# A change to a kernel

A Trainium2 kernel in Tile. Each change is traced through the code before it is run; then its result is given, and at the end why.

## The inputs

From the reference program:

~~~python
D_MODEL = 1024
BATCH = 1
SEQ = 1024
DEPTH = 1
N_META = 16
HGRN_HEAD_V = 128
HGRN_WIDTH = D_MODEL // 2
HGRN_HEADS = HGRN_WIDTH // HGRN_HEAD_V
HGRN_EXPAND = 128
HGRN_KDIM = HGRN_HEADS * HGRN_EXPAND
CHUNK = 64
POOL_WINDOWS = (2, 4, 8, 16)
POOL_GROUPS = len(POOL_WINDOWS)
POOL_WIDTH = D_MODEL // 2
POOL_GROUP_DIM = POOL_WIDTH // POOL_GROUPS
D_FF = 2816
CONV_WIDTH = 3
EPS = 1e-6
LOG_FLOOR = 1e-30
SPLITS = (HGRN_KDIM, HGRN_KDIM, HGRN_WIDTH, HGRN_WIDTH, POOL_WIDTH, D_MODEL, D_MODEL)
IN_COLS = sum(SPLITS)
kernel_name = "hybrid_hgrn2_pool_convffn_trunk"
_drawn_inputs = setup_inputs
def setup_inputs(seed: int = 0) -> dict:
    key = jax.random.key(seed)
    ks = jax.random.split(key, 24)
    nrm = lambda k, shape, s: jax.random.normal(k, shape, jnp.float32) * s
    gain = lambda k, shape: 1.0 + nrm(k, shape, 0.05)
    return {
        "x": nrm(ks[0], (BATCH, SEQ, D_MODEL), 1.0),
        "meta_tokens": nrm(ks[1], (N_META, D_MODEL), 1.0),
        "mix_norm_pre": gain(ks[2], (DEPTH, D_MODEL)),
        "mix_norm_post": gain(ks[3], (DEPTH, D_MODEL)),
        "w_in": nrm(ks[4], (DEPTH, D_MODEL, IN_COLS), D_MODEL ** -0.5),
        "hgrn_lower_bounds": nrm(ks[5], (DEPTH, HGRN_KDIM), 0.5),
        "hgrn_out_norm": gain(ks[6], (DEPTH, HGRN_WIDTH)),
        "w_branch_hgrn": nrm(ks[7], (DEPTH, HGRN_WIDTH, D_MODEL), HGRN_WIDTH ** -0.5),
        "pool_proj": nrm(ks[8], (DEPTH, POOL_GROUPS, POOL_GROUP_DIM, POOL_GROUP_DIM), POOL_GROUP_DIM ** -0.5),
        "pool_scale": gain(ks[9], (DEPTH, POOL_WIDTH)),
        "w_branch_pool": nrm(ks[10], (DEPTH, POOL_WIDTH, D_MODEL), POOL_WIDTH ** -0.5),
        "w_out": nrm(ks[11], (DEPTH, D_MODEL, D_MODEL), D_MODEL ** -0.5),
        "ffn_norm_pre": gain(ks[12], (DEPTH, D_MODEL)),
        "ffn_norm_post": gain(ks[13], (DEPTH, D_MODEL)),
        "ffn_w_gate": nrm(ks[14], (DEPTH, D_MODEL, D_FF), D_MODEL ** -0.5),
        "ffn_w_up": nrm(ks[15], (DEPTH, D_MODEL, D_FF), D_MODEL ** -0.5),
        "ffn_conv_w": nrm(ks[16], (DEPTH, CONV_WIDTH, D_FF), CONV_WIDTH ** -0.5),
        "ffn_conv_b": nrm(ks[17], (DEPTH, D_FF), 0.02),
        "ffn_w_down": nrm(ks[18], (DEPTH, D_FF, D_MODEL), D_FF ** -0.5),
    }
def setup_inputs(seed=0):
    import zlib
    import numpy as np
    out = dict(_drawn_inputs(seed))
    spreads = {}
    factors = {'ffn_conv_b': 4.908}
    for name, (base, spread) in spreads.items():
        noise = np.random.default_rng([zlib.crc32(name.encode()), seed]).standard_normal(out[name].shape)
        drawn = base * np.exp(spread * noise) if base else spread * noise
        out[name] = __import__('jax').numpy.asarray(drawn.astype(out[name].dtype))
    for name, factor in factors.items():
        out[name] = (out[name] * factor).astype(out[name].dtype)
    return out
~~~

## The kernel

This version passes the check below. Parts that the changes do not touch are left out, as marked.

~~~python
from contextlib import ExitStack
import concourse.bass as bass
import concourse.tile as tile
from concourse import mybir
from concourse.masks import make_identity
from concourse._compat import with_exitstack
F32 = mybir.dt.float32
F32R = mybir.dt.float32r
U8 = mybir.dt.uint8
AF = mybir.ActivationFunctionType
ALU = mybir.AluOpType
P = 128
D = 1024
SEQ = 1024
NM = 16
L = SEQ + NM
# ... lines 17 to 19 left out
TQ = L - T0
# ... lines 21 to 25 left out
SEAM = (("W", "W", "W", "W", "W", "W", "0.take", "1.take 0.add W 0.square m.join 0.norm 1.add 1.square 1.norm"),
        ("", "0.feat | W 1.load", "W 1.feat m.joined m.take", "W m.add m.square", "W m.norm", "W", "m.feat 2.take 2.add", "2.square 3.take 2.norm 3.add", "W 3.square 4.take 3.norm 4.add 4.square 4.norm"),
        ("2.load", "W 2.feat", "W", "3.feat W quarters", "4.feat W 4.sums 4.t2 4.neg", "W 4.t1 4.b22",
         "5.take 4.d3 5.add 4.t3", "5.square 6.take 5.norm 6.add 4.t4", ""))
SEAM4 = ("6.square 5.feat 7.take 6.norm 7.add", "7.square 5.sums 7.norm", "6.feat 5.t2 5.neg 6.sums", "", "7.feat 6.t2 6.neg 7.sums", "7.t2 5.t1 6.t1", "", "7.neg 7.t1 5.b22", "6.b22 5.d3 6.d3 7.b22", "5.t3 7.d3 6.t3 7.t3 5.t4 6.t4 7.t4")
HEADS = 4
NCH = 8
FF = 2816
KF = FF // P
POOL_WINDOWS = (2, 4, 8, 16)
EPS = 1e-6
LOG_FLOOR = 1e-30
# ... lines 38 to 43 stand in the diff
HP = 528
HO = 16 - HALO
EARLY = 4
# ... lines 47 to 54 stand in the diff
U0 = LP - L
NRAW = 3
ZA = 4
AHEAD = 3
ORDER = ("p1 p1 p1 p1 h0 F2 p1 h0 p1 h0 p1 Qa2 p1 p1 p1 p1 p1 h0 h0 c2 h1 w1 Qb2 h0 w0 Fa3 h1 h0 h2 h0 h0 h2 w4 h1 "
         "h0 h1 h1 h2 l0 Fb3 w4 c3 h1 h0 Q3 h0 h2 h2 h1 h3 h1 w4 l1 h2 h2 l2 l3 h1 h1 w2 h3 BB0 h2 h2 h3 h2 w5 BB1 "
         "h3 h1 BB2 h3 BB3 w5 h1 h3 BB4 h3 h2 BB5 w3 sa1 h3 h3 h3 sa0 h2 BB6 h3 h1 w5 h2 BB7 sa2 w5 h3 sa3 BA1 BA5 "
         "BA6 BA2 BA4 h3 BA0 BA3 BA7")
POOLED = ("e1k.0 e1k.3 kdsub.2 lk32.1 lk4.1 lq32.1 lq64.3 lq8.0 osg.2 wBA2 wBA6 wBA7 wBB2 wF0 wF3 wPP2 wPV0 wPV1 "
# ... lines 64 to 70 stand in the diff
CH_ALL = [(0, 348), (348, 346), (694, 346)]
CH_Q = [(0, CW), (CW, CW), (2 * CW, CW)]
@with_exitstack
def trunk_kernel(ctx: ExitStack, tc: tile.TileContext, x, meta_tokens, mix_norm_pre,
                 mix_norm_post, w_in, hgrn_lower_bounds, hgrn_out_norm, w_branch_hgrn,
                 pool_proj, pool_scale, w_branch_pool, w_out, ffn_norm_pre, ffn_norm_post,
                 ffn_w_gate, ffn_w_up, ffn_conv_w, ffn_conv_b, ffn_w_down, out):
    nc = tc.nc
    act, dve, pool_e, pe = nc.scalar, nc.vector, nc.gpsimd, nc.tensor
    cnt = [0]
    const = ctx.enter_context(tc.tile_pool(name="const", bufs=1))
    upool = ctx.enter_context(tc.tile_pool(name="upool", bufs=2))
    wst = ctx.enter_context(tc.tile_pool(name="wst", bufs=3))
    PSUM = bass.MemoryType.PSUM
    stage = {}
    def open_pool(key, bufs, space=bass.MemoryType.SB):
        stage[key] = ExitStack()
        cnt[0] += 1
        stage[key, "p"] = stage[key].enter_context(
            tc.tile_pool(name=f"{key}{cnt[0]}", bufs=bufs, space=space, reuse_waits="tile"))
# ... lines 91 to 97 left out
    def slot(n, dtype=F32, name="s"):
        return stage["fm", "p"].tile([P, n], dtype, tag="fm", name=nm(name), padded_shape=[P, LP])
    def ubig(dtype, name, n=KD * LP):
        return upool.tile([P, n], dtype, tag="u", name=nm(name), padded_shape=[P, KD * LP])
    def bank(name="ps"):
        return stage["ps", "p"].tile([P, 512], F32, tag="ps", name=nm(name))
# ... lines 104 to 109 left out
        return wst.tile([P, 1024], F32, tag="wraw", name=nm("wraw"), bufs=NRAW)
    def small(shape, name, tag, bufs=4):
        return sm.tile(shape, F32, tag=tag, name=nm(name), bufs=bufs)
    def rr(a):
        return a.bitcast(F32)
    open_pool("fm", FM_SLOTS)
    stage["sm"] = ExitStack()
    sm = stage["sm"].enter_context(tc.tile_pool(name="sm", bufs=4))
    open_pool("ps", 8, PSUM)
    eps_t = const.tile([P, 1], F32, name="eps_t")
    dve.memset(eps_t, EPS)
    act.activation(small([P, 1], "std", "ns"), eps_t, AF.Sqrt)
    ident = const.tile([P, P], F32, name="ident")
    make_identity(nc, ident)
    ones = const.tile([P, P], F32, name="ones")
    pool_e.memset(ones, 1.0)
    onesr = const.tile([P, P], F32R, name="onesr")
# ... lines 127 to 130 left out
    def wsplit(src, n_k, n_c, eng=dve):
        raw = wst.tile([P, n_k * n_c], F32, tag="wraw", name=nm("wraw"), bufs=NRAW, padded_shape=[P, 1024])
        nc.sync.dma_start(raw.rearrange("p (k c) -> p k c", k=n_k), src)
        hi = wst.tile([P, n_k * n_c], F32R, tag="whi", name=nm("whi"), padded_shape=[P, 1024])
        lo = wst.tile([P, n_k * n_c], F32R, tag="wlo", name=nm("wlo"), padded_shape=[P, 1024])
        act.copy(hi, raw)
        eng.tensor_tensor(lo, raw, rr(hi), ALU.subtract)
        return [(hi.rearrange("p (k c) -> p k c", k=n_k), lo.rearrange("p (k c) -> p k c", k=n_k))]
    def wsplit2(*srcs):
        raw, (hi, lo) = wraw_tile(), (wst.tile([P, 1024], F32R, tag=t, name=nm(t)) for t in ("whi", "wlo"))
# ... lines 141 to 143 left out
        act.copy(hi, raw)
# ... lines 145 to 162 left out
        pe.matmul(ps, ahi, bhi, start=first, stop=False)
        pe.matmul(ps, ahi, blo, start=False, stop=False)
        pe.matmul(ps, alo, bhi, start=False, stop=last)
# ... lines 166 to 169 left out
    def proj_parts(w, col, n_k, xs, chunks, ws=None, name="pj", by_bank=0):
        if ws is None:
            ws, = wsplit(wblock(w, 0, n_k, col, P), n_k, P)
        whi, wlo = ws
        banks = [bank(name) for _ in chunks]
# ... lines 175 to 184 left out
        for (lo, n), ps in zip(chunks, banks):
# ... lines 186 to 188 left out
    class Strassen:
# ... lines 190 to 203 left out
        def ahead(self, n):
            while len(self.got) < min(len(self.seq), self.at + n):
# ... lines 206 to 215 left out
                    self.hi = wst.tile([P, 1024], F32R, tag="whi", name=nm("whi"))
# ... lines 217 to 220 left out
                act.copy(hi, src)
                (pool_e if 4 <= i < 2 * self.early else dve).tensor_tensor(lo, src, rr(hi), ALU.subtract)
# ... lines 223 to 229 left out
        def load_unit(self, u):
# ... lines 231 to 241 left out
            sa, sb = slot(1024, name="swa"), slot(1024, name="swb")
            s1, s2, s3, s4 = (t[:, i * 512 : (i + 1) * 512].rearrange("p (k c) -> p k c", k=4)
                              for t in (sa, sb) for i in range(2))
            pool_e.tensor_tensor(s1, a21, a22, ALU.add)
            pool_e.tensor_tensor(s2, s1, a11, ALU.subtract)
            pool_e.tensor_tensor(s3, a11, a21, ALU.subtract)
            pool_e.tensor_tensor(s4, a12, s2, ALU.subtract)
# ... lines 249 to 255 left out
        def product(self, u, p, onto=None):
# ... lines 257 to 264 left out
            for k in range(4):
                xh, xl = (self.bq[q + h][k * len(self.bq[q + h]) // 4] for h in "hl")
                kk = k % xh.shape[1]
                xh, xl = xh[:, kk, :], xl[:, kk, :]
# ... lines 269 to 293 left out
        def half(self, key, i, n, name):
            if key not in self.halves:
                self.halves[key] = slot(LP, name=name)
            return self.halves[key][:, i * LP // 2 : i * LP // 2 + n]
# ... lines 298 to 303 left out
        def first(self, u):
# ... lines 305 to 307 left out
            return (lambda: act.copy(self.p1s[u], self.product(u, "P1")),
# ... lines 309 to 338 left out
        def finish(self, at=0):
# ... lines 340 to 350 left out
    def parts(q, d, bq):
        n = 4 // len(bq[q])
        return [(slice(i * n, (i + 1) * n), t[:, :, d]) for i, t in enumerate(bq[q])]
    def put(q, src, d, eng, bq=None):
        for (ks, hi), (_, lo) in zip(parts(q + "h", d, bq or fq), parts(q + "l", d, bq or fq)):
            act.copy(hi, src[:, ks])
            eng.tensor_tensor(lo, src[:, ks], rr(hi), ALU.subtract)
# ... lines 358 to 363 left out
    def norm_steps(row, rows, gbc):
# ... lines 365 to 369 left out
        for j in range(2):
            n = slice(j * 512, (j + 1) * 512)
            dve.scalar_tensor_tensor(un[:rows, n], row[:rows, n], rstd[:rows], gbc[:rows, n], ALU.mult, ALU.mult)
# ... lines 373 to 375 left out
    def feature_steps(un, rows, uhi, ulo, t_at, more=None):
        for j in range(2):
            pt = bank("pt")
# ... lines 379 to 383 left out
            act.copy(h, src)
# ... lines 385 to 396 left out
    row_tiles = [(0, NM)] + [(NM + P * i, P) for i in range(NCH)]
# ... lines 398 to 414 left out
    NPR = 4 * KF + 3 * HEADS
    for at, n, src in ((0, 3 * KF, ffn_conv_w[0].rearrange("j (f p) -> (j f) p", p=P)),
                       (3 * KF, KF, ffn_conv_b[0].rearrange("(f p) -> f p", p=P)),
                       (4 * KF, HEADS, hgrn_lower_bounds[0].rearrange("(h p) -> h p", p=P)),
                       (4 * KF + HEADS, HEADS, hgrn_out_norm[0].rearrange("(h p) -> h p", p=P)),
                       (4 * KF + 2 * HEADS, HEADS, pool_scale[0].rearrange("(h p) -> h p", p=P))):
        nc.sync.dma_start(prow[at : at + n], src)
    par = const.tile([P, NPR], F32, name="par")
    cvw = par[:, : 3 * KF].rearrange("p (j f) -> p j f", j=3)
    cvb = par[:, 3 * KF : 4 * KF]
    lbt, ong, psc = (par[:, 4 * KF + i * HEADS : 4 * KF + (i + 1) * HEADS] for i in range(3))
    lb = const.tile([P, HEADS], F32, name="lb")
    oml = const.tile([P, HEADS], F32, name="oml")
    lbu = const.tile([P, HEADS], F32, name="lbu")
    omlu = const.tile([P, HEADS], F32, name="omlu")
    def params():
        pt = bank("pp")
        pe.transpose(pt[:, :NPR], prow[:NPR], ident[:NPR, :NPR])
        dve.tensor_copy(par, pt[:, :NPR])
        act.activation(onesr, ones, AF.Copy, scale=1.0 / P)
        gam = const.tile([P, HEADS], F32, name="gam")
        gsum = const.tile([P, HEADS], F32, name="gsum")
# ... lines 437 to 439 left out
        dve.tensor_tensor(gam, gam, gsum, ALU.mult)
        dve.tensor_tensor(lb, gam, gam, ALU.subtract)
        dve.tensor_scalar(lb, lb, 0.0, 1.0, ALU.max, ALU.min)
        dve.tensor_scalar(oml, lb, -1.0, 1.0, ALU.mult, ALU.add)
        dve.tensor_scalar(lbu, lb, LUP, None, ALU.mult)
        dve.tensor_scalar(omlu, oml, LUP, None, ALU.mult)
    junk_bank = bank("pj")
    def warm(n):
        for _ in range(n):
            pe.matmul(junk_bank[:, :P], ones, ident, start=True, stop=True)
    wi = []
    def split_wi(raw):
        if len(wi) < 3:
            hi, lo = (wst.tile([P, 1024], F32R, tag=t, name=nm(t)) for t in ("whi", "wlo"))
        else:
            hi, lo = slot(1024, F32R, "wihi"), slot(1024, F32R, "wilo")
        act.copy(hi, raw)
        dve.tensor_tensor(lo, raw, rr(hi), ALU.subtract)
        wi.append((hi, lo))
    def v_mm(ps, t0, k):
        hi, lo = wi[k // 2]
        c = slice((k % 2) * 512, (k % 2) * 512 + 512)
# ... lines 462 to 467 left out
    def v_out(ps, t0):
        if t0 == 0:
            act.copy(vm_hl[: 2 * NM], ps[: 2 * NM, :])
            nc.sync.dma_start(vm_low[:NM], vm_hl[NM : 2 * NM])
        else:
            v = slot(512, name="v")
            act.copy(v, ps)
# ... lines 475 to 480 left out
    def sums_of(t0):
        a = slice(t0 - 512, t0 - 512 + P)
# ... lines 483 to 490 left out
    def v_feat(i):
        if i < len(vtiles):
            t0, rows = vtiles[i]
            to_features(uns[i], rows, uhi, ulo, t0, sums_of(t0) if t0 >= NM + 5 * P else None)
            if t0 == 0:
                act.copy(um[:, :, :NM], rr(uhi[:, :, :NM]))
                dve.tensor_copy(um[:, :, NM:], rr(ulo[:, :, :NM]))
    vd = dram.tile([NCH, P, 512], F32, name="vscr")
    vmd = dram.tile([NM, 512], F32, name="vmscr")
    um = slot(2 * NM * KD, F32R, "um").rearrange("p (k c) -> p k c", k=KD)
    vm_ = slot(D, name="vm")
# ... lines 502 to 508 stand in the diff
    pool_e.affine_select(out=mtmp, in_=mtmp, compare_op=ALU.is_ge, fill=0.0, base=0,
# ... lines 510 to 525 stand in the diff
        return uhi[:, k, lo : lo + n], ulo[:, k, lo : lo + n]
    def u_q(k, lo, n):
        return uhi[:, k, T0 + lo : T0 + lo + n], ulo[:, k, T0 + lo : T0 + lo + n]
    def blocks(t, lo, h):
        return t[:, lo:L].rearrange("p (b two h) -> p b two h", two=2, h=h)
    heads = [dict() for _ in range(HEADS)]
    def eng(op):
        return pool_e if op in POOLED else dve
    sgs = {}
    def post_sigmoids(pf):
        kk, f = slot(L, name="kk"), slot(L, name="f")
        for (lo, n), ps in zip(CH_ALL, pf):
            act.activation(f[:, lo : lo + n], ps[:, :n], AF.Sigmoid)
            act.activation(kk[:, lo : lo + n], ps[:, :n], AF.Sigmoid, scale=-1.0)
        return kk, f
    def post_f(h, pf):
        b, f2 = slot(L, name="b"), slot(L, name="f2")
        kk, f = post_sigmoids(pf)
        return lambda: all_of(chain_steps(h, kk, b, f, f2))
    def chain_steps(h, kk, b, f, f2):
        act.activation(f2, f, AF.Identity, scale=omlu[:, h : h + 1], bias=lbu[:, h : h + 1])
        act.activation(f, f, AF.Identity, scale=oml[:, h : h + 1], bias=lb[:, h : h + 1])
        yield
        dve.tensor_scalar(f2, f2, 1.0, LOG_FLOOR * LUP, ALU.min, ALU.max)
        dve.tensor_scalar(f, f, LSPLIT, None, ALU.max)
        yield
        act.activation(f2, f2, AF.Ln)
# ... lines 553 to 564 stand in the diff
        for (lo, n), ps in zip(CH_Q, pq):
            act.activation(q[:, T0 + lo : T0 + lo + n], ps[:, :n], AF.Copy, scale=oml[:, h : h + 1])
        heads[h]["q"] = q
    PARTS = ("kk", "q", "f") + LEVELS + ("qs", "kd")
    hd = dram.tile([2, len(PARTS), P, L], F32, name="hscr0")
    def hpart(z, h=0):
        return hd[h, PARTS.index(z)]
    def load_part(z, h=0):
        t = slot(L, name=f"r{z}")
        lo = T0 if z == "q" else NM if z in LEVELS or z == "qs" else 0
        nc.sync.dma_start(t[:, lo:], hpart(z, h)[:, lo:])
        return t
    def spill(o_, banks):
        kind, h = o_
        if kind == "Q":
            post_q(h, banks)
            nc.sync.dma_start(hpart("q", h)[:, T0:], heads[h].pop("q")[:, T0:L])
            return
        for z, t in zip(("kk", "f"), post_sigmoids(banks)):
            nc.sync.dma_start(hpart(z, h), t)
    def prepare(h):
        f = load_part("f", h)
        yield True
        kk, b, f2 = load_part("kk", h), slot(L, name="b"), slot(L, name="f2")
        for _ in chain_steps(h, kk, b, f, f2):
# ... lines 590 to 595 left out
        for _ in meta_in(h, em, b, kk):
            yield True
        for lv in LEVELS:
            d = slot(L, name="d")
            for _ in level_steps(h, lv, d, q, kk, b):
                yield True
            nc.sync.dma_start(hpart(lv, h)[:, NM:], d[:, NM:L])
        for z in ("qs", "kd"):
            t = slot(L, name=z)
            for _ in (qs_steps if z == "qs" else kd_steps)(h, t, q, kk, b):
                yield True
            lo = NM if z == "qs" else 0
            nc.sync.dma_start(hpart(z, h)[:, lo:], t[:, lo:L])
# ... lines 609 to 611 left out
        for _ in e1_steps(h, f, q, kk):
            yield True
        nc.sync.dma_start(hpart("q", h)[:, T0:], q[:, T0:L])
        nc.sync.dma_start(hpart("kk", h), kk)
    def meta_in(h, em, b, kk):
        def over(t):
            return t[:, :NM].rearrange("p (o t) -> p o t", o=1).to_broadcast([P, HALO, NM])
        e3 = em.rearrange("p (i t) -> p i t", i=HALO)
        last = b[:, T0:NM].rearrange("p (i o) -> p i o", o=1).to_broadcast([P, HALO, NM])
# ... lines 621 to 623 left out
        dve.tensor_tensor(e3, e3, over(kk), ALU.mult)
    def level_steps(h, lv, d, q, kk, b):
        nb = SEQ // (2 * lv)
        bb, db = blocks(b, NM, lv), blocks(d, NM, lv)
        mid = bb[:, :, 0, lv - 1 : lv]
        eng(f"sub{lv}.{h}").tensor_tensor(db.rearrange("p b two h -> p b (two h)"), bb.rearrange("p b two h -> p b (two h)"),
                          mid.to_broadcast([P, nb, 2 * lv]), ALU.subtract)
# ... lines 631 to 634 left out
        eng(f"lq{lv}.{h}").tensor_tensor(db[:, :, 1, :], db[:, :, 1, :], blocks(q, NM, lv)[:, :, 1, :], ALU.mult)
        eng(f"lk{lv}.{h}").tensor_tensor(db[:, :, 0, :], db[:, :, 0, :], blocks(kk, NM, lv)[:, :, 0, :], ALU.mult)
    def qs_steps(h, qs, q, kk, b):
        act.activation(qs[:, NM:], b[:, NM:], AF.Exp)
        yield
        ebl = heads[h]["ebl"] = small([P, NCH], "ebl", "ebl", 2)
        dve.tensor_copy(ebl.rearrange("p (c t) -> p c t", t=1),
                        qs[:, NM:L].rearrange("p (c t) -> p c t", t=P)[:, :, P - 1 : P])
        eng(f"qsmul.{h}").tensor_tensor(qs[:, NM:], qs[:, NM:], q[:, NM:], ALU.mult)
    def kd_steps(h, kd, q, kk, b):
        for t0, n, w in ((0, 1, NM), (NM, NCH, P)):
            bc = b[:, t0 : t0 + n * w].rearrange("p (c t) -> p c t", t=w)
            kc = kd[:, t0 : t0 + n * w].rearrange("p (c t) -> p c t", t=w)
            eng(f"kdsub.{h}").tensor_tensor(kc, bc[:, :, w - 1 : w].to_broadcast([P, n, w]), bc, ALU.subtract)
        yield
        act.activation(kd, kd, AF.Exp)
        eng(f"kdmul.{h}").tensor_tensor(kd, kd, kk, ALU.mult)
    def e1_steps(h, lf, q, kk):
        e1 = slot(SEQ, name="e1")
        lo2, q2, k2 = (t[:, NM:].rearrange("p (b two) -> p b two", two=2)[:, :, 1] for t in (lf, q, kk))
# ... lines 655 to 657 left out
        eng(f"e1q.{h}").tensor_tensor(q2, q2, e1[:, : SEQ // 2], ALU.mult)
        eng(f"e1k.{h}").tensor_tensor(k2, k2, e1[:, SEQ // 2 :], ALU.mult)
# ... lines 660 to 662 left out
    def head_steps(h):
        early = ("F", h) in FIRST_JOBS
        if not early:
            q, kk, b, lf = (heads[h][z] for z in ("q", "kk", "b", "f"))
        heads[h]["v"] = slot(NCH * P, name="vh")
        vmeta = small([NM, P], "vmeta", "vmt", 2)
        nc.sync.dma_start(vmeta, vmd[:, h * P : (h + 1) * P])
        nc.sync.dma_start(heads[h]["v"].rearrange("p (c v) -> p c v", c=NCH),
                          vd[:, :, h * P : (h + 1) * P].rearrange("c p v -> p c v"))
        sc = slot(NCH * P, name="sc")
        scm = small([NM, 2 * HALO], "scm", "scm", 2)
# ... lines 674 to 680 stand in the diff
                pe.matmul(pm[:NM, i * HALO : (i + 1) * HALO], em[:, i * NM : (i + 1) * NM], q[:, T0:NM], start=True,
                          stop=True)
            act.copy(scm, pm[:NM, : 2 * HALO])
        def level_in(lv):
            if early:
                return load_part(lv, h)
            d = slot(L, name="d")
            all_of(level_steps(h, lv, d, q, kk, b))
            return d
        def level_mm(lv, qk):
            ps = bank("sl")
            half = lv >= 32
            for c in range(NCH):
                t = NM + c * P
                if half:
                    for i in range(P // (2 * lv)):
                        s, n = t + 2 * lv * i, 2 * lv * i
# ... lines 698 to 705 stand in the diff
                copy = act.copy if f"lo{lv}.{h}" in ON_ACT else dve.tensor_copy
                o3 = sc.rearrange("p (c t) -> p c t", c=NCH)
                p3 = ps[:, : NCH * lv].rearrange("p (c h) -> p c h", c=NCH)
                for i in range(P // (2 * lv)):
                    n = 2 * lv * i
# ... lines 711 to 718 stand in the diff
        for pair in ((2, 4), (8, 16), (32, 64)):
            pend = [(lv, level_in(lv)) for lv in pair]
            if pair[0] == 2 and not early:
                all_of(meta_in(h, em, b, kk))
            yield
            if pair[0] == 2:
                meta_mm()
            for i, (lv, d) in enumerate(pend):
                level_out(lv, level_mm(lv, d))
                if i == 0:
                    yield
        if early:
            qs, kd, kk = (load_part(z, h) for z in ("qs", "kd", "kk"))
        else:
            qs, kd = slot(L, name="qs"), slot(L, name="kd")
            all_of(qs_steps(h, qs, q, kk, b))
            all_of(kd_steps(h, kd, q, kk, b))
            all_of(e1_steps(h, lf, q, kk))
        ebl = heads[h]["ebl"]
        yield
        kt = slot(NCH * P, name="kt")
        for j in range(2):
            pt = bank("pt")
            for i in range(4):
                t = NM + (4 * j + i) * P
                pe.transpose(pt[:, i * P : (i + 1) * P], kd[:, t : t + P], ident)
            act.copy(kt[:, j * 512 : (j + 1) * 512], pt)
        pm = bank("pt")
        pe.transpose(pm[:NM, :P], kd[:, :NM], ident)
# ... lines 748 to 761 stand in the diff
        pe.matmul(ps[:, :P], ktm, vmeta, start=True, stop=True)
        act.copy(st[:, :P], ps[:, :P])
        for j in range(2):
            ps = bank("ds")
            cs = [c for c in range(4 * j, 4 * j + 4) if c < NCH - 1]
            for c in cs:
                i = c - 4 * j
                pe.matmul(ps[:, i * P : (i + 1) * P], kt[:, c * P : (c + 1) * P], V(c, h), start=True, stop=True)
            for c in cs:
                i = c - 4 * j
                dve.scalar_tensor_tensor(st[:, (c + 1) * P : (c + 2) * P], st[:, c * P : (c + 1) * P],
                                         ebl[:, c : c + 1], ps[:, i * P : (i + 1) * P], ALU.mult, ALU.add)
# ... lines 774 to 777 left out
        pm = bank("po")
# ... lines 779 to 782 left out
        act.copy(o[:, :HALO], pm[:, : 2 * HALO : HALO + 1])
        for j in range(2):
            ps = bank("po")
            for i in range(4):
                c = 4 * j + i
                t = NM + c * P
                pe.matmul(ps[:, i * P : (i + 1) * P], V(c, h), sc[:, c * P : (c + 1) * P], start=True, stop=False)
                pe.matmul(ps[:, i * P : (i + 1) * P], st[:, c * P : (c + 1) * P], qs[:, t : t + P],
                          start=False, stop=True)
            act.copy(o[:, HALO + j * 512 : HALO + (j + 1) * 512], ps)
        act.activation(rs, o, AF.Square)
        rh, rl = split(rs, "r", eng(f"rsl.{h}"))
        yield
        for lo, n in CH_Q:
            ps = bank("ms")
# ... lines 798 to 801 left out
        dve.scalar_tensor_tensor(o, o, ong[:, h : h + 1], rs, ALU.mult, ALU.mult)
        eng(f"osg.{h}").tensor_tensor(o, o, sgs[h], ALU.mult)
        heads[h] = dict(o=o)
    ppw = []
    phi, plo = [None] * HEADS, [None] * HEADS
    vps = {}
    pd = dram.tile([HEADS, 2, P, TQ], F32, name="pscr")
    def pool_sums(g, vp):
        w = POOL_WINDOWS[g]
        s1 = slot(L, name="s1")
        s2 = slot(L, name="s2") if w > 2 else None
        cur, step = vp, 1
        bufs = [s1, s2]
        while step < w:
# ... lines 816 to 818 left out
            pool_e.tensor_tensor(nxt[:, a:L], cur[:, a:L], cur[:, a - step : L - step], ALU.add)
            cur, step = nxt, 2 * step
            yield True
        if w > T0 + 1:
            c1 = small([P, 1], "c1", "c1", 2)
            dve.tensor_reduce(c1, vp[:, 0 : T0 + 1], mybir.AxisListType.X, ALU.add)
            dve.tensor_scalar(cur[:, T0 : T0 + 1], c1, float(w) / (T0 + 1), None, ALU.mult)
        dve.scalar_tensor_tensor(cur[:, T0:L], cur[:, T0:L], 1.0 / w, vp[:, T0:L], ALU.mult, ALU.subtract)
        yield True
        xs = split(cur[:, T0:L], "pl")
        yield True
        out_ = [slot(TQ, F32R, n) for n in ("phi", "plo")]
        for lo, n, o in ((0, HT, HN // 2 - HALO), (HT, HN, 0)):
            ps = pair("pp")
            cuts = [(o, min(n, 512 - o)), (512, n + o - 512)][: 1 + (n + o > 512)]
            for i, (a, b) in enumerate(((0, 0), (0, 1), (1, 0))):
# ... lines 835 to 839 left out
            dve.scalar_tensor_tensor(lo_, d, psc[:, g : g + 1], rr(hi), ALU.mult, ALU.subtract)
            yield True
        for i, t in enumerate(out_):
            nc.sync.dma_start(pd[g, i], rr(t))
    def load_ppw():
        raw, both = slot(4 * P, name="ppr"), slot(8 * P, F32R, "ppw")
        nc.sync.dma_start(raw.rearrange("p (g d) -> p g d", g=HEADS), pool_proj[0].rearrange("g c d -> c g d"))
        yield True
        act.copy(both[:, : 4 * P], raw)
        dve.tensor_tensor(both[:, 4 * P :], raw, rr(both[:, : 4 * P]), ALU.subtract)
        ppw.append(both.rearrange("p (h g d) -> p h g d", h=2, g=HEADS))
    def load_pooled(g):
        phi[g], plo[g] = (slot(TQ, F32R, n) for n in ("phi", "plo"))
        for i, t in enumerate((phi[g], plo[g])):
            nc.sync.dma_start(rr(t), pd[g, i])
    def split(src, name, eng=dve):
        hi, lo_ = slot(TQ, F32R, name + "h"), slot(TQ, F32R, name + "l")
        act.copy(hi, src)
        eng.tensor_tensor(lo_, src, rr(hi), ALU.subtract)
        return hi, lo_
    sas, sbs, z = {}, {}, {}
    sd = dram.tile([2 * KD + HEADS, P, TQ], F32, name="sscr")
    def put_gate(u, i, h, a, b, c=None):
        if u >= V_UNIT:
            if (u, i) not in vps:
                vps[u, i] = slot(L, name="vp")
            d = vps[u, i][:, slice(HF, L) if h else slice(0, HF)]
# ... lines 867 to 870 left out
        at = slice(HT, TQ) if h else slice(0, HT)
# ... lines 872 to 883 left out
    def post_branch(d, m, qa):
        for (lo, n), ps in zip(CH_Q, qa):
            dve.tensor_tensor(d[m][:, lo : lo + n], d[m][:, lo : lo + n], ps[:, :n], ALU.mult)
# ... lines 887 to 892 left out
    def job(kind, i):
        if kind == "F":
# ... lines 895 to 897 left out
        if kind == "BA":
            return (wblock(w_branch_hgrn[0], 0, HEADS, i * P, P), HEADS, a_x, CH_Q, lambda r: post_branch(sas, i, r))
        return (wblock(w_branch_pool[0], 0, HEADS, i * P, P), HEADS, p_x, CH_Q, lambda r: post_branch(sbs, i, r))
# ... lines 901 to 907 left out
        return wst.tile([P, 1024], F32R, tag=tag, name=nm(tag), bufs=NRAW)
    in_gates = [True]
    def keep(*what, lo=None):
        tiles_ = [ktile("whi"), ktile("wlo") if lo is None else lo]
        at = [KEPT.index(key) for key, _ in what]
        for i, (_, src) in enumerate(what):
# ... lines 914 to 918 left out
            act.copy(hi, src)
            dve.tensor_tensor(lo, src, rr(hi), ALU.subtract)
        for h, t in enumerate(tiles_):
# ... lines 922 to 924 left out
            for i, n in enumerate(at):
# ... lines 926 to 932 left out
        raw = ktile("wraw")
# ... lines 934 to 940 left out
            t = rr(ktile("wraw")).rearrange("p (k c) -> p k c", k=4)
# ... lines 942 to 955 left out
    order = ORDER.split()
    order = [(o_[:-1], int(o_[-1])) for o_ in order]
    SPILL = [i for n, (k, i) in enumerate(order) if k == "BB" and sum(k == "h" for k, _ in order[n:]) > SPILL_OVER]
# ... lines 959 to 967 left out
    def halo_sums(bq, d):
        for h in "hl":
            for ks, t in parts("t2" + h, d, bq):
                act.copy(t, rr(bq["b11" + h][0][:, ks, d]))
# ... lines 972 to 977 left out
    def gate_steps(d):
# ... lines 979 to 982 left out
        s_ = slice(d.start - NM, d.stop - NM)
        a, b = (slice(d.start + o, d.stop + o) for o in (0, HN))
# ... lines 985 to 1006 left out
    ds = [slice(0, NM)] + [slice(NM + i * P, NM + (i + 1) * P) for i in range(4)]
    gate_units = [(WIN, c + 2 * P * j) for c, n in ((CA, KD), (CB, KD), (CG, GS), (CV, HEADS)) for j in range(n // 2)]
    gates = Strassen(gate_units, GATE_RUN, EARLY, gq,
                     lambda u: NM if u >= V_UNIT else HALO, put_gate, whole_gate, NM)
    vb = [bank("pv") for _ in range(2)]
    E = mybir.EngineType
    with tc.manual_schedule(engines={E.Activation, E.DVE, E.PE}):
# ... lines 1014 to 1047 left out
        for i in range(2, len(vtiles)):
            ps = bank("pv")
# ... lines 1050 to 1063 left out
            if i == len(vtiles) - 1:
                gl = Loader([[o_] for o_ in FIRST_JOBS], lambda o_: [(o_, wsplit(*job(*o_)[:2], P)[0])])
# ... lines 1066 to 1068 left out
        for h, o_ in enumerate(FIRST_JOBS):
            left = len(FIRST_JOBS) - h
# ... lines 1071 to 1114 left out
    jobs_ = [(k.rstrip("a"), i) for k, i in order if k[0].isupper() and k[-1] != "b" and (k, i) not in FIRST_JOBS]
    branch = [o_ for o_ in jobs_ if o_[0] in ("BA", "BB")]
    pairs = {o_: branch[i : i + 2] for i, o_ in enumerate(branch) if i % 2 == 0}
    loader = Loader([pairs.get(o_, [o_]) for o_ in jobs_ if o_ in pairs or o_ not in branch],
                    lambda *js: zip(js, wsplit2(*(job(*o_)[0] for o_ in js)) if len(js) == 2 else
                                    wsplit(*job(*js[0])[:2], P, eng("w%s%d" % js[0]))))
    def split_z(c, k):
# ... lines 1122 to 1124 left out
        zh, zl = zc[:, :n], zc[:, n : 2 * n]
        act.copy(zh, z[k][:, a : a + n])
        dve.tensor_tensor(zl, z[k][:, a : a + n], rr(zh), ALU.subtract)
        if c == 0:
            zm = zc[:, 2 * n :]
            act.copy(zm[:, :HALO], z[k][:, :HALO])
# ... lines 1131 to 1139 stand in the diff
        if (kind, i) in FIRST_JOBS or (kind == "c" and ("F", i) in FIRST_JOBS):
            continue
        if kind == "w":
            next(keeps[i], None)
            continue
        if kind == "l":
            load_pooled(i)
            continue
        if kind == "sa":
            ahl[i] = split(heads[i]["o"], "a")
            continue
        if kind == "c":
            after["F", i]()
# ... lines 1153 to 1171 left out
        if kind in ("BA", "BB"):
            load_gate(sas if kind == "BA" else sbs, kind == "BB", i)
            if kind == "BA" and i in SPILL:
                sbs[i] = slot(TQ, name="sb")
# ... lines 1176 to 1187 left out
        after[kind, i] = post(banks)
# ... lines 1189 to 1200 left out
    for name, names in (("v1", ("b11h", "b11l", "b21h", "b21l")), ("v2", ("b22h", "b22l", "t1h", "t1l"))):
# ... lines 1202 to 1204 left out
        fq.update({q: [t[:, i, :, o : o + (HT if o else HN)]] for i, q in enumerate(names)})
    def add_quarters(*names):
        for q in names:
            two_halves(fq, q)
        halo_sums(fq, slice(0, HALO))
# ... lines 1210 to 1215 left out
        hi, lo = (wst.tile([P, D], F32R, tag=t, name=nm(t)) for t in ("whi", "wlo"))
# ... lines 1217 to 1219 left out
    def wo_split(c, k, raw, hi, lo):
        act.copy(hi, raw)
        if c == 0:
            pool_e.tensor_tensor(lo, raw, rr(hi), ALU.subtract)
            pool_e.dma_start(wlos[k], rr(lo))
        return hi, lo
    class Mixer:
        def __init__(self):
            self.uses, self.loads, held = [], [], []
            for c in range(3):
                for k in KS[c]:
# ... lines 1231 to 1233 left out
                    self.uses.append(max(i for i, l in enumerate(self.loads) if l[1] == k))
# ... lines 1235 to 1258 left out
        return slot(n, name=nm(name))
    def to_quarters(un, t_at, n, pt, eng):
# ... lines 1261 to 1265 left out
        if t_at < HT:
            src = pt.rearrange("p (j k t) -> p j k t", j=2, k=4) if n == P else pt.rearrange("p j (k t) -> p j k t", k=4)
            hi, lo = (v1.rearrange("p (j h) k t -> p h j k t", h=2)[:, h, :, :, HO + t_at : HO + t_at + n] for h in range(2))
            act.copy(hi, src)
            dve.tensor_tensor(lo, src, rr(hi), ALU.subtract)
            return {}
        s_ = slice(t_at - HT, t_at - HT + n)
        d = slice(s_.start + HALO, s_.stop + HALO)
# ... lines 1274 to 1276 left out
        act.copy(both, pt)
# ... lines 1278 to 1280 left out
        neg, t4 = lambda: negdiff(pool_e, t2, t2, "b21", d), lambda: put("t4", t2, d, pool_e if t_at < HT + P else dve)
        q1, q2 = lambda: put("t1", t1, s_, dve), lambda: put("b22", c22, s_, eng)
        d3, q3 = lambda: dve.tensor_tensor(c12, c22, c12, ALU.subtract), lambda: put("t3", c12, s_, dve)
        return dict(sums=sums, t2=lambda: put("t2", t2, d, dve), neg=neg, t1=q1, b22=q2, d3=d3, t3=q3, t4=t4)
    def combine(eng, dst, src, op, q, d):
        for h in "hl":
            for ks, t in parts(q + h, d, fq):
                eng.tensor_tensor(dst[:, ks], src[:, ks], rr(t), op)
            src = dst
    def negdiff(eng, dst, src, q, d):
        eng.tensor_tensor(dst, rr(fq[q + "h"][0][:, :, d]), src, ALU.subtract)
        eng.tensor_tensor(dst, rr(fq[q + "l"][0][:, :, d]), dst, ALU.add)
# ... lines 1293 to 1297 left out
    def mix_tile(c, at, w, x_, i):
        (whi, wlo), (zh, zl) = w, z_at[c * KD + at][:2]
        t = slice(i * P, (i + 1) * P)
        for j in range(2):
            n = slice(j * 512, (j + 1) * 512)
            mm3(x_[:, n], (zh[:, t], zl[:, t]), (whi[:, n], wlo[:, n]), at == 0, at == KD - 1)
    def mix_meta(at, w, x_):
        zm = z_at[at][2]
        for j in range(2):
            n = slice(j * 512, (j + 1) * 512)
# ... lines 1308 to 1310 left out
    class Row:
        def __init__(self, t0, n, x_):
            self.t0, self.n, self.x, self.todo = t0, n, x_, {}
        def join(self):
            both, self.low = slot(D, name="pmh"), slot(D, name="pml")
            act.copy(both[: 2 * HALO], self.x[: 2 * HALO])
# ... lines 1317 to 1320 left out
        def take(self):
# ... lines 1322 to 1324 left out
            dve.tensor_tensor(self.m[:n], self.x[:n], g2[:n], ALU.mult)
# ... lines 1326 to 1333 left out
        def add(self):
            m, n = self.m, self.n
            self.root(n, "m")
            dve.scalar_tensor_tensor(m[:n], m[:n], self.scale(n, "m"), rows.pop(self.t0)[:n], ALU.mult, ALU.add)
# ... lines 1338 to 1342 left out
        def norm(self):
            n = self.n
            dve.scalar_tensor_tensor(self.un[:n], self.m[:n], self.scale(n, "n"), g3[:n], ALU.mult, ALU.mult)
        def feat(self):
            self.todo = to_quarters(self.un, self.t0, self.n, pair("pt"), pool_e if self.t0 in LATE_ON_POOL else dve)
# ... lines 1348 to 1353 left out
    def store_y(m):
        y, k = ya_[m], m % KH
        s3 = slot(512, name="ys")
        pool_e.tensor_tensor(s3, y[:, 0], y[:, 1], ALU.add)
        if m < KH:
            nc.sync.dma_start(ysum[k][:, 0:2], y)
            nc.sync.dma_start(ysum[k][:, 3:6], s3.rearrange("p (o t) -> p o t", o=1).to_broadcast([P, 3, 512]))
        else:
            nc.sync.dma_start(ysum[k][:, 6], y[:, 0])
            nc.sync.dma_start(ysum[k][:, 2], y[:, 1])
            pool_e.dma_start(ysum[k][:, 1:4:2], y[:, 1:2].to_broadcast([P, 2, 512]), accum_op=ALU.add)
            pool_e.dma_start(ysum[k][:, 5], s3, accum_op=ALU.add)
    def sum_w(k):
# ... lines 1367 to 1370 left out
        for n, (d, src) in enumerate(((0, up_[:, 1]), (1, dn[:, 1]), (3, wsum[k][:, 0]), (2, wsum[k][:, 3]))):
            later.append((tick[0] + (1, 1, 2, 3)[n], wsum[k][:, d], src))
    later, tick = [], [0]
    def add_later(all_=False):
        tick[0] += 1
        for e in [e for e in later if all_ or e[0] <= tick[0]]:
            later.remove(e)
            pool_e.dma_start(e[1], e[2], accum_op=ALU.add)
# ... lines 1379 to 1386 left out
    def conv(m):
# ... lines 1388 to 1390 left out
        dve.tensor_scalar(a, g[:, 2 : 2 + SEQ], cvw[:, 2, m : m + 1], cvb[:, m : m + 1], ALU.mult, ALU.add)
        for j in (1, 0):
            dve.scalar_tensor_tensor(a, g[:, j : j + SEQ], cvw[:, j, m : m + 1], a, ALU.mult, ALU.add)
        act.activation(a, a, AF.Gelu_apprx_tanh)
    def put_ffn(u, i, h, a, b, c=None):
        j, up = UNITS[u]
        m = 2 * j + i
        d = ffn.half(("u", u), 1, HN, "w") if up else gate_tile(m)[:, slice(HT, TQ) if h else slice(0, HT)]
# ... lines 1399 to 1402 left out
    def mul_up(u, m, h, d):
        up = UNITS[u][1]
        if up and m < KH:
            dve.scalar_tensor_tensor(ya_[m][:, h], d, -1.0, ya_[m][:, h], ALU.mult, ALU.mult)
        elif up:
            dve.tensor_tensor(ya_[m][:, h], ya_[m][:, h], d, ALU.mult)
# ... lines 1409 to 1429 left out
    def load_ops(s_, k):
# ... lines 1431 to 1433 left out
        lft, rgt = slice(0, 512), slice(512, 1024)
# ... lines 1435 to 1442 left out
            y, w = wst.tile([P, 1024], F32, tag="whi", name=nm("yt")), wraw_tile()
# ... lines 1444 to 1451 left out
    def cut(hi, lo, src):
        act.copy(hi, src)
        dve.tensor_tensor(lo, src, rr(hi), ALU.subtract)
    def prep(s_, k):
# ... lines 1456 to 1464 left out
        return [((yh[:, h], yl[:, h]), (wh[:, h], wl[:, h])) for h in (slice(0, 512), slice(512, 1024))]
    z_at.update(enumerate(z0))
# ... lines 1467 to 1485 left out
    def run(*steps):
        for s_ in steps:
            i, what = s_.split(".") if "." in s_ else ("", s_)
# ... lines 1489 to 1497 left out
    with tc.manual_schedule(engines={E.PE, E.Activation, E.DVE, E.Pool}):
        for i in (1, "m", 0):
            R[i] = Row(0 if i == "m" else HALO + i * P, HALO if i == "m" else P, pair("pm"))
        for c in range(3):
            for at in range(KD - LAST):
                first_, _, then_ = SEAM[c][at].rpartition("|")
                step(c, at, *first_.split())
                run(*then_.split())
# ... lines 1506 to 1511 left out
            for n_, i in enumerate(TILES[c]):
# ... lines 1513 to 1523 left out
                run(*SEAM[c][KD - LAST + n_].split())
        ffn.lead, ffn.whole_pair = 3, True
        x = {}
        def first(e):
# ... lines 1528 to 1530 left out
            act.copy(ffn.p1s[e], x[e][:, o : o + n])
        def second(e):
# ... lines 1533 to 1535 left out
            act.copy(d, x[e][:, o : o + n])
# ... lines 1537 to 1556 left out
    def multiply(banks, ops, first, last, tiles=range(NT)):
# ... lines 1558 to 1569 left out
        held[k] = (hi[:, :512], lo[:, :512]), (hi[:, 512:], lo[:, 512:])
    items = [(s_, k) for s_ in range(3) for k in range(KH)]
    held = {}
# ... lines 1573 to 1681 left out
~~~

## The check

Each version is built for the chip and then run in the instruction-level simulator with its race detector on. The run must end, and the outputs must be finite and agree with the reference within bounds. A version can fail by a data race, a semaphore race, a deadlock, NaN or inf, wrong values, a read of memory that it has not written, or a refusal by the build. The simulator fills memory that was never written with NaN and refuses most reads of bytes that still belong to an earlier tile. Tile gives a tile its slot at its first write; tiles of one tag take their slots in the order in which the code first writes them, while other ready work may be reordered; a deadlock over slots is found when the kernel is built. The race detector takes semaphore waits and drains, with what follows from them, as order. Queue order serves between TensorE's matmuls and transposes, except in the row-tile case below; on another engine it does not order a compute instruction's write after an earlier compute instruction's read, whatever the distance. It also counts as data races, when nothing orders them, two engines on one PSUM bank and 32-partition quadrant, reads included; two matmuls from different row tiles of one tiling mode into one bank and quadrant; and two Pool instructions in which different Q7 cores both read or both write the same 16 partitions, the cores being counted from each operand's start partition. A wait on an engine's compute instruction covers its earlier compute instructions. Most reads of SBUF or PSUM bytes last written under another tensor's name are refused, padding included.

## Change 1, to the kernel above

~~~diff
--- before.py
+++ after.py
@@ -38,6 +38,7 @@
 LSPLIT = 2.0 ** -60
 LUP = 2.0 ** 60
 KT = 6
+BLK = 32
 HT = 514
 HN = HT - HALO
 HF = HN + NM
@@ -47,8 +48,8 @@
 FIRST_JOBS = (("F", 0), ("Q", 0), ("F", 1), ("Q", 1))
 EARLY_HEADS = [h for k, h in FIRST_JOBS if k == "F"]
 SUMS_AT = {5: (2,), 6: (2, 1), 8: (3,), 9: (1, 3), 10: (1, 4), 11: (4, 0), 12: (0, 0)}
-FM_SLOTS = 27
-LP = 1056
+FM_SLOTS = 26
+LP = 1088
 GS = HEADS
 V_UNIT = KD + GS // 2
 GATE_RUN = [0, 8, 1, 3, 2, 10, 9, 4, 11, 6, 5, 7]
@@ -64,7 +65,7 @@
           "wQ0 qsmul.1 lq2.1 wQ2 sub2.3 lk32.3 lq4.2 sub8.0 lq32.0 lk64.1 sub8.3 lk2.1 qsmul.0 sub4.2 lq8.3 lq32.3 "
           "lk16.1 lq2.0 lk8.1 sub32.2 lf.1 lq4.3 sub4.1 e1q.2 sub2.0 qsmul.3 lq4.0 lk8.3 sub64.1 lq8.2 lq4.1 sub2.2 "
           "lk4.2 e1k.2 e1k.1 wQ3 kdsub.1").split()
-ON_ACT = "lo32.0 lo32.1 lo64.0 lo64.1 lo32.2 lo64.2 lo64.3".split()
+ON_ACT = "lo32.0 lo32.1 lo64.0 lo64.1 lo32.2 lo64.2 lo64.3 lodg0.0 lodg0.1 lodg0.2 lodg0.3 lodg1.0 lodg1.1 lodg1.2 lodg1.3 lodg2.0 lodg2.1 lodg2.2 lodg2.3 lodg3.0 lodg3.1 lodg3.2 lodg3.3".split()
 SPILL_OVER = 4
 GSTEPS = "p....pp.p.....pp...p...ptp.p.p.ppp.b.p..ttttbtttb.ttbbpbbttttbttbtttbb.tbt.bt.bppt.t"
 TRUNC = False
@@ -502,7 +503,7 @@
     vm_hl, vm_low = vm_[:, :512], vm_[:, 512:]
     LEVELS = (2, 4, 8, 16, 32, 64)
     masks = {}
-    mbase = const.tile([P, P], U8, name="mbase")
+    mbase = const.tile([P, BLK], U8, name="mbase")
     mtmps = slot(P + len(LEVELS) * P // 2, name="mtmps")
     mtmp = mtmps[:, :P]
     pool_e.memset(mtmp, 1.0)
@@ -510,16 +511,20 @@
                          pattern=[[-2, P // 2], [0, 2]], channel_multiplier=1)
     pool_e.affine_select(out=mtmp, in_=mtmp, compare_op=ALU.is_ge, fill=0.0, base=0,
                          pattern=[[2, P // 2], [1, 2]], channel_multiplier=-1)
-    pool_e.tensor_copy(mbase, mtmp)
-    for i, h in enumerate(LEVELS):
+    for n in range(0, P, BLK):
+        r = slice(n, n + BLK)
+        pool_e.tensor_copy(mbase[r], mtmp[r, r])
+    for i, h in enumerate(LEVELS[:4]):
         mt = mtmps[:, P + i * P // 2 : P + (i + 1) * P // 2]
         pool_e.memset(mt, 1.0)
         pool_e.affine_select(out=mt, in_=mt, compare_op=ALU.is_ge, fill=0.0, base=0,
                              pattern=[[-2 * h, P // (2 * h)], [0, h]], channel_multiplier=1)
         pool_e.affine_select(out=mt, in_=mt, compare_op=ALU.is_ge, fill=0.0, base=h - 1,
                              pattern=[[2 * h, P // (2 * h)], [0, h]], channel_multiplier=-1)
-        masks[h] = const.tile([P, P // 2], U8, name=f"mask{h}")
-        pool_e.tensor_copy(masks[h], mt)
+        masks[h] = const.tile([P, BLK // 2], U8, name=f"mask{h}")
+        for n in range(0, P, BLK):
+            r = slice(n, n + BLK)
+            pool_e.tensor_copy(masks[h][r], mt[r, n // 2 : (n + BLK) // 2])
     def V(c, h):
         return heads[h]["v"][:, c * P : (c + 1) * P]
     def u_all(k, lo, n):
@@ -553,12 +558,9 @@
         act.activation(f, f, AF.Ln)
         yield
         eng(f"lf.{h}").tensor_tensor(f, f, f2, ALU.add)
-        if ("F", h) not in FIRST_JOBS:
-            dve.tensor_tensor_scan(b, keep_on[0], f, 0.0, ALU.mult, ALU.add)
-        else:
-            for lo in range(NM - P, L, P):
-                t = slice(max(lo, 0), lo + P)
-                dve.tensor_tensor_scan(b[:, t], ones[:, : t.stop - t.start], f[:, t], 0.0, ALU.mult, ALU.add)
+        for lo in range(NM - P, L, P):
+            t = slice(max(lo, 0), lo + P)
+            dve.tensor_tensor_scan(b[:, t], ones[:, : t.stop - t.start], f[:, t], 0.0, ALU.mult, ALU.add)
         heads[h].update(kk=kk, b=b, f=f)
     def post_q(h, pq):
         q = slot(L, name="q")
@@ -674,7 +676,9 @@
         em = heads[h]["em"] if early else small([P, HALO * NM], "em", "em", 2)
         if early:
             q = load_part("q", h)
+        dg = dgs[:, h * NCH * BLK : (h + 1) * NCH * BLK]
         pool_e.memset(sc, 0.0)
+        pool_e.memset(dg, 0.0)
         def meta_mm():
             pm = bank("sm")
             for i in range(HALO):
@@ -698,8 +702,10 @@
                         pe.matmul(ps[n : n + lv, c * lv : (c + 1) * lv], qk[:, s : s + lv], qk[:, s + lv : s + 2 * lv],
                                   start=True, stop=True)
                     continue
-                rhs = qk[:, t : t + P].rearrange("p (b two h) -> p b two h", two=2, h=lv)[:, :, 1, :]
-                pe.matmul(ps[:, c * 64 : (c + 1) * 64], qk[:, t : t + P], rhs, start=True, stop=True)
+                for n in range(0, P, BLK):
+                    k = qk[:, t + n : t + n + BLK]
+                    rhs = k.rearrange("p (b two h) -> p b two h", two=2, h=lv)[:, :, 1, :]
+                    pe.matmul(ps[n : n + BLK, c * BLK // 2 : (c + 1) * BLK // 2], k, rhs, start=True, stop=True)
             return ps
         def level_out(lv, ps):
             if lv >= 32:
@@ -711,8 +717,9 @@
                     copy(o3[n : n + lv, :, n + lv : n + 2 * lv], p3[n : n + lv])
                 return
             nb = P // (2 * lv)
-            o4 = sc.rearrange("p (c b two h) -> p c b two h", c=NCH, two=2, h=lv)[:, :, :, 1, :]
-            p4 = ps.rearrange("p (c b h) -> p c b h", c=NCH, h=lv)
+            nb = BLK // (2 * lv)
+            o4 = dg.rearrange("p (c b two h) -> p c b two h", c=NCH, two=2, h=lv)[:, :, :, 1, :]
+            p4 = ps[:, : NCH * BLK // 2].rearrange("p (c b h) -> p c b h", c=NCH, h=lv)
             m4 = masks[lv].rearrange("p (o b h) -> p o b h", o=1, h=lv).to_broadcast([P, NCH, nb, lv])
             dve.copy_predicated(o4, m4, p4)
         pend = []
@@ -748,14 +755,22 @@
         ktm = small([NM, P], "ktm", "ktm", 2)
         act.copy(ktm, pm[:NM, :P])
         yield
-        for j in range(2):
-            ps = bank("sb")
-            for i in range(4):
-                t = NM + (4 * j + i) * P
-                pe.matmul(ps[:, i * P : (i + 1) * P], kk[:, t : t + P], q[:, t : t + P], start=True, stop=True)
-            dve.copy_predicated(sc[:, j * 512 : (j + 1) * 512].rearrange("p (c t) -> p c t", c=4),
-                                mbase.rearrange("p (o t) -> p o t", o=1).to_broadcast([P, 4, P]),
-                                ps.rearrange("p (c t) -> p c t", c=4))
+        ps = bank("sb")
+        for c in range(NCH):
+            for n in range(0, P, BLK):
+                t = NM + c * P + n
+                pe.matmul(ps[n : n + BLK, c * BLK : (c + 1) * BLK], kk[:, t : t + BLK], q[:, t : t + BLK], start=True,
+                          stop=True)
+        d3 = dg.rearrange("p (c t) -> p c t", c=NCH)
+        dve.copy_predicated(d3, mbase.rearrange("p (o t) -> p o t", o=1).to_broadcast([P, NCH, BLK]),
+                            ps[:, : NCH * BLK].rearrange("p (c t) -> p c t", c=NCH))
+        for n in range(0, P, BLK):
+            r = slice(n, n + BLK)
+            o3 = sc[r].rearrange("p (c t) -> p c t", c=NCH)[:, :, r]
+            if f"lodg{n // BLK}.{h}" in ON_ACT:
+                act.copy(o3, d3[r])
+            else:
+                eng(f"dg{n // BLK}.{h}").tensor_copy(o3, d3[r])
         yield
         st = slot(NCH * P, name="st")
         ps = bank("ds")
@@ -1131,9 +1146,7 @@
             dve.tensor_tensor(zm[:, HALO:], z[k][:, :HALO], rr(zm[:, :HALO]), ALU.subtract)
             return zh, zl, zm
         return zh, zl
-    keep_on = [slot(L, name="keep_on")]
-    pool_e.memset(keep_on[0], 1.0)
-    pool_e.memset(keep_on[0][:, NM:].rearrange("p (c t) -> p c t", t=P)[:, :, :1], 0.0)
+    dgs = slot(HEADS * NCH * BLK, name="dgs")
     z0 = []
     gens, after, halves_of = {}, {}, {}
     for kind, i in order:
~~~

### Trace

1. The hunks in order.
- `BLK = 32`, a new constant.
- `FM_SLOTS` 27 to 26 and `LP` 1056 to 1088. This touches tag "fm", `ubig` (`KD * LP`), `U0 = LP - L` and `half`.
- `ON_ACT` gains every `lodg{0..3}.{0..3}`.
- `mbase` becomes [128, 32]. `masks[h]` becomes [128, 16], for levels 2, 4, 8, 16 only. Pool fills them in 32-partition pieces.
- `chain_steps`: the scan always runs in pieces against `ones`; `keep_on` is dropped.
- `head_steps`: `dg`, a 256-column slice of `dgs`, is zeroed by Pool.
- `level_mm`, lv < 32: four [32, 16] matmuls per chunk into bank "sl".
- `level_out`, lv < 32: the predicated copy goes into `dg`.
- Base level: one bank "sb" of [32, 32] matmuls, a predicated copy into `dg`, four copies into `sc`.
- `dgs = slot(1024)` replaces `keep_on`.

2. Space. The fm pool took 27 × 1056 × 4 = 114048 B and now takes 26 × 1088 × 4 = 113152 B, 896 B less. `KD` is in lines left out; the printed `at == KD - 1` over D = 1024 and `KD * LP` point to 8. Then `upool` grows by 2 × 8 × 32 × 4 = 2048 B. The masks shrink from 128 + 6 × 64 = 512 B to 32 + 4 × 16 = 96 B, or 160 B at 32 B padding. The net growth is about 750 to 800 B per partition. The Trainium skill, SBUF — State Buffer, gives about 208 KiB usable. fm, `upool` (69632 B) and `wst` (three tags × 3 × 4096 = 36864 B) make 219648 B, already above 212992 B. The same sum for the passing code is 114048 + 67584 + 36864 = 218496 B, also above it, so that estimate is not the binding limit; the active size is 229376 B. `const`, `sm` and `NRAW` overrides sit partly in lines left out, so the total cannot be formed. The margin stays unknown.

3. `LP` elsewhere. `U0` goes from 16 to 48. `half` places its second half at 544 instead of 528, and `n` ≤ `HF` = `HN` + 16 ≤ 530 fits in 544. The uses of `U0` are left out. `dgs` has 4 × 8 × 32 = 1024 columns, inside 1088.

4. Slot count. Do 26 slots suffice? `keep_on` held one fm slot from its memset to the last non-early scan (head 3's chain). `dgs` is first written by head 0's `pool_e.memset(dg, 0.0)` at the first "h0" and is held to head 3's copies, near the end of `ORDER`. So from "c3" to the late "h3" steps one more slot is held than before, with one slot fewer in the pool: headroom drops by 2 there and by 1 everywhere else. In that span heads 1, 2, 3 overlap with `v`, `sc`, `q`, `kk`, `b`, `f`, level tiles, `qs`, `kd`, `kt`, `st`, plus `phi`/`plo` (8 slots after l0 to l3) and the `sbs` gates. The lifetimes of the gates, `keeps`, the Strassen tiles and the seam phases are in lines left out. The live peak cannot be counted from the printed lines, and a deadlock over slots remains possible but not shown.

5. Masks. `mtmp[r, r]` for n = 0, 32, 64, 96 takes the diagonal blocks of the pair mask, so `mbase[p, j]` = mask(p, n + j). For level h, column j of `mt` is block j // h; the mask is 1 where 2h·b ≤ p ≤ 2h·b + h − 1. Partitions 32 to 63 at h = 2 cover b = 8 to 15, columns 16 to 31, which is `n // 2 : (n + BLK) // 2`. At h = 16, n = 96: b = 3, columns 48 to 63, equally matched. The slices hold every 1 of the old mask.

6. Pool race rule on those copies. Cores are counted from each operand's start partition. The copy at n = 32 reads `mtmp` partitions 32 to 63, counted as cores 0 and 1. Which other Pool instruction reads those partitions? The second `affine_select` reads `mtmp` whole, partitions 32 to 47 by core 2. It also writes `mtmp`, so the copy has a read-after-write on it and Tile emits the wait; a wait covers the engine's earlier instructions. The four copies touch disjoint partitions of `mtmp` and of `mbase`. For levels, the copy of level 2 reads `mt` columns 128 to 191 and the memset of level 4 writes columns 192 to 255 of the same tile: different bytes, and on that tile a read against a write; but the copies from n = 32 on also write `masks[h]`, counted from their own start partition, which makes a both-write pair with that memset. Level 4's `affine_select` and level 2's copies both read `mtmps` partitions 32 to 63 through differently counted cores, but in disjoint columns. The printed rule names the same 16 partitions, not bytes, so disjoint columns do not exempt the pair. Tile supplies the semaphores for tracked overlaps; whether it also does so for this pair is not shown by the printed lines. This is a residual risk.

7. Scan. `lo` runs −112, 16, ..., 912: slices [0, 16), [16, 144), ..., [912, 1040). Each starts from 0.0 with multiplier 1, the same resets as `keep_on`'s zeros at 16 + 128c. Every column of `b` is written.

8. Level matmuls. K = 128 partitions from 0, M = 32, N = 16, output partitions 0, 32, 64, 96. These are column tiles in one row group. The Trainium skill, PSUM — Partial Sum Buffer, states that different column tiles may share a bank. Each matmul has `start=True, stop=True`, so cleared bits lose no sum. Columns `c * 16` to `(c + 1) * 16` run to 128 at c = 7; all 128 partitions × 128 columns that `p4` reads are written. The Trainium skill, TensorE: Matmul & The Clock Gate, lists 96 among legal tile positions and measures a 4×4 packing.

9. `level_out`. With lv = 2, `nb` = 8: `o4` is [128, 8, 8, 2], `p4` 128 = 8 × 8 × 2, `m4` 16 = 8 × 2. With lv = 16, `nb` = 1, h = 16. `dg` and the mask both start at partition 0; the PSUM input is single. `dg` is zeroed first, under the name `dgs`, and each head has its own columns h × 256.

10. Base level and the copy into `sc`. `ps[n : n + 32, c * 32 : (c + 1) * 32]` fills 256 columns; t peaks at 16 + 896 + 96 + 32 = 1040. `q` is written from `T0` < 16, so t ≥ 16 is covered. `act.copy(o3, d3[r])` writes rows r, columns r of each chunk, with equal start partitions. Does it overwrite levels 32 or 64? Level 32 writes rows 0–31, columns 32–63 and rows 64–95, columns 96–127; level 64 writes rows 0–63, columns 64–127. None lies on a diagonal block. All sixteen `lodg` names are in `ON_ACT`, so ScalarE does each copy. The base copy follows `e1_steps` as before, and the "po" matmuls read `sc` after it.

11. Weighing. No printed line gives a fault: indices, masks, initial writes and PSUM use all close. The open items are the slot peak of step 4 (deadlock at build), the Pool read pairing of step 6, and the byte margin of step 2; none is established. The riskiest new access is the predicated write into `dg`, closed by `pool_e.memset(dg, 0.0)` and the full coverage of `ps[:, : NCH * BLK // 2]`. The forecast is a pass, with a slot deadlock the likeliest alternative.

Verdict before the run: it passes the check (chance of passing: 57 in 100).

### Result

The version deadlocked.

~~~text
DeadlockException: Deadlock detected!
Tile vmeta_640_4935 (needed by I-4936, InstDMACopy from kernel.py::671) is waiting for a slot of tag 'vmt' of pool 'sm' (bufs=2); all of that tag's slots are held by vmeta_544_4098, vmeta_569_4289.
Tile whi_651_4975 (needed by I-4977, InstTensorCopy from kernel.py::934) is waiting for a slot of tag 'whi' of pool 'wst' (bufs=3); all of that tag's slots are held by whi_553_4155, whi_604_4635, whi_625_4811.
Tile wraw_692_5312 (needed by I-5313, InstDMACopy from kernel.py::957) is waiting for a slot of tag 'wraw' of pool 'wst' (bufs=3); all of that tag's slots are held by wraw_584_4407, wraw_670_5093, wraw_691_5310.
Tile scm_642_4939 (needed by I-5103, InstTensorCopy from kernel.py::687) is waiting for a slot of tag 'scm' of pool 'sm' (bufs=2); all of that tag's slots are held by scm_546_4102, scm_571_4293.
Tile pt_680_5196 (needed by I-5197, InstMatmult from kernel.py::751) is waiting for a slot of tag 'ps' of pool 'ps495' (bufs=8); all of that tag's slots are held by ds_667_5074, ds_668_5077, ds_669_5086, pbb_675_5140, pbb_676_5141, pbb_677_5142, pt_679_5190, sm_672_5100.
Tile st_666_5073 (needed by I-5076, InstTensorCopy from kernel.py::778) is waiting for a slot of tag 'fm' of pool 'fm1' (bufs=26); all of that tag's slots are held by b_606_4647, d_645_4949, dgs_505_3741, f_609_4650, kd_658_5013, kk_523_3853, kk_608_4649, o_613_4702, phi_601_4594, phi_653_4979, phi_661_5027, phi_663_5031, plo_602_4595, plo_654_4980, plo_662_5028, plo_664_5032, q_555_4165, q_627_4819, qs_657_5012, rqs_636_4928, sc_545_4101, sc_570_4292, sc_641_4938, vh_543_4097, vh_568_4288, vh_639_4934.
If the tiles on a line above must be live at the same time, raise bufs= for their tag or give some of them another tag.
  line 1690, in kernel: with _tile.TileContext(nc, schedule_with_timeline_sim=True) as tc:
~~~

## Trying a fix

The message's last full line names the fault: `st_666` waits for tag 'fm', and the 26 names fill `bufs=26`. Step 4 left this open. The sc/vh triples (545/543, 570/568, 641/639) are likely heads 1, 2 and 3. In `ORDER`, head 1's tenth step, writing `st`, stands between `h3`'s first two. `keep_on` ended at `c3`; `dgs` is still held, and the change cut `FM_SLOTS` to 26. The other lines' waits follow likely from this. Restoring 27 alone gives `st` a slot but likely leaves none for head 1's `o`. So a repair needs 27 slots and one fewer held. `sc` is now first written at level 32, yet its memset holds a slot from the first step. Deferring it offsets `dgs` until head 2's base copies; head 3's 256 columns move to `const`.

~~~diff
--- before.py
+++ after.py
@@ -49,6 +49,6 @@
 EARLY_HEADS = [h for k, h in FIRST_JOBS if k == "F"]
 SUMS_AT = {5: (2,), 6: (2, 1), 8: (3,), 9: (1, 3), 10: (1, 4), 11: (4, 0), 12: (0, 0)}
-FM_SLOTS = 26
-LP = 1088
+FM_SLOTS = 27
+LP = 1056
 GS = HEADS
 V_UNIT = KD + GS // 2
@@ -514,5 +514,5 @@
     for n in range(0, P, BLK):
         r = slice(n, n + BLK)
-        pool_e.tensor_copy(mbase[r], mtmp[r, r])
+        dve.tensor_copy(mbase[r], mtmp[r, r])
     for i, h in enumerate(LEVELS[:4]):
         mt = mtmps[:, P + i * P // 2 : P + (i + 1) * P // 2]
@@ -525,5 +525,5 @@
         for n in range(0, P, BLK):
             r = slice(n, n + BLK)
-            pool_e.tensor_copy(masks[h][r], mt[r, n // 2 : (n + BLK) // 2])
+            dve.tensor_copy(masks[h][r], mt[r, n // 2 : (n + BLK) // 2])
     def V(c, h):
         return heads[h]["v"][:, c * P : (c + 1) * P]
@@ -677,6 +677,5 @@
         if early:
             q = load_part("q", h)
-        dg = dgs[:, h * NCH * BLK : (h + 1) * NCH * BLK]
-        pool_e.memset(sc, 0.0)
+        dg = dg_last if h == HEADS - 1 else dgs[:, h * NCH * BLK : (h + 1) * NCH * BLK]
         pool_e.memset(dg, 0.0)
         def meta_mm():
@@ -710,4 +709,6 @@
         def level_out(lv, ps):
             if lv >= 32:
+                if lv == 32:
+                    pool_e.memset(sc, 0.0)
                 copy = act.copy if f"lo{lv}.{h}" in ON_ACT else dve.tensor_copy
                 o3 = sc.rearrange("p (c t) -> p c t", c=NCH)
@@ -1147,5 +1148,6 @@
             return zh, zl, zm
         return zh, zl
-    dgs = slot(HEADS * NCH * BLK, name="dgs")
+    dgs = slot((HEADS - 1) * NCH * BLK, name="dgs")
+    dg_last = const.tile([P, NCH * BLK], F32, name="dg_last")
     z0 = []
     gens, after, halves_of = {}, {}, {}
~~~

In `ORDER`, `dgs` now ends at head 2's ninth step, and a deferred `sc` offsets it from `c3` until then, so the slot count should not exceed the passing version's. `const` gains 1024 B, while `upool` loses 2048 B and fm gains 896 B against the failing version: 128 B less in all. The Pool mask copies, step 6's open pairing across Q7 cores, move to VectorE. Risks: VectorE's order before the manual schedule, or a hidden race. A pass is likelier than not. Chance of passing: 70 in 100.

The patched version passed the check.

The run confirms that the patched version builds and passes; it was not run on a chip. It cures the fault. "So a repair needs 27 slots and one fewer held" is stronger than the runs show: none shown here restores 27 slots alone, and the claim guessed at lines left out around `o`. The runs therefore do not show whether deferring `sc`, adding `dg_last` and moving the mask copies to VectorE were needed. Given up: the 1088-wide slot and the mask copies on Pool.

## Why change 1 failed

The deciding rule comes from the check: a tile takes its slot at its first write, in code order within its tag, and a deadlock over slots is found when the kernel is built. Before the change, `FM_SLOTS = 27` protected these lines. The patch restores the slot and makes up for the one that `dgs` holds by writing `sc` later; `LP` sets a slot's width, not the number of slots, and 1056 columns hold `dgs`.

On a chip. The build stops while the instructions are being ordered, so no program exists and nothing reaches a chip.

The trace in hindsight. Step 4 asked the right question and found "one more slot is held than before, with one slot fewer in the pool". It then stopped at "The live peak cannot be counted from the printed lines", and step 11 treated it as an alternative, saying "none is established".

A rough count from printed lines was available around `h3`'s first steps in `ORDER`: `load_pooled` holds two slots per group (8 for four groups), three overlapping heads each hold `vh` and `sc` (6), plus `dgs`: 15 before any `q`, `kk`, `b`, `f`, `d`, `qs`, `kd`, `o` or `st`. That leaves 11 of 26 slots for all of those, in a hand-ordered schedule that had passed with 27 slots, which should have outweighed the clean index checks.

Step 4's "by 1 everywhere else" is slightly off: between the old memset of `keep_on` and head 0's first write of `dgs`, the freed slot makes up for the lost one. Step 2's aside citing `NRAW` overrides was idle: `NRAW = 3` equals the pool's `bufs`. Step 8's "in one row group" is inexact: K = 128 spans all four 32-row strips, so what the matmuls share is one row tile, and its conclusion stands. The failing run says nothing of the Pool pairing of step 6: the build stopped before the race detector ran, and the patched version moves those copies.

To carry over. When a change lowers a shared tag's slot count or adds a tile of that tag that lives across an interleaved phase, count the live tiles of that tag at the busiest point of the issue order, even roughly, before accepting it.
